# Final residual-sum and second layer-norm stage: sums and statistics redistributed across TensorE, VectorE, ScalarE and GpSimd

A Trainium2 kernel in raw Bass, reviewed for correctness before it was run.

## The reference

~~~python
import math
import jax, jax.numpy as jnp
from jax import lax
import numpy as np
D_MODEL = 1024
BATCH = 1
SEQ = 512
DEPTH = 1
D_A = D_MODEL
CONV_A_WIDTH = 3
D_R = (D_MODEL * 5) // 4
N_RG_BLOCKS = 10
RG_BLOCK = D_R // N_RG_BLOCKS
CONV_R_WIDTH = 4
RG_C = 8.0
SPLITS = (D_A, 2 * D_A, 3 * D_A, 3 * D_A + D_R, 3 * D_A + 2 * D_R, 3 * D_A + 2 * D_R + D_MODEL)
D_IN = 3 * D_A + 2 * D_R + 2 * D_MODEL
N_EXPERTS = 16
N_GROUPS = 4
EXPERTS_PER_GROUP = N_EXPERTS // N_GROUPS
TOP_K = 2
D_FF_EXPERT = D_MODEL // 2
DN_ALPHA = (2.0 * DEPTH) ** 0.25
DN_BETA = (8.0 * DEPTH) ** -0.25
LN_EPS = 1e-5
kernel_name = 'hybrid_conv_rglru_grouped_moe_deepnorm'
def layer_norm(x, g, b):
    xf = x.astype(jnp.float32)
    mu = jnp.mean(xf, axis=-1, keepdims=True)
    var = jnp.mean(jnp.square(xf - mu), axis=-1, keepdims=True)
    return ((xf - mu) * lax.rsqrt(var + LN_EPS) * g.astype(jnp.float32) + b.astype(jnp.float32)).astype(x.dtype)
def causal_dwconv(u, w):
    k_width = w.shape[0]
    s = u.shape[1]
    up = jnp.pad(u, ((0, 0), (k_width - 1, 0), (0, 0)))
    y = up[:, 0:s] * w[0]
    for k in range(1, k_width):
        y = y + up[:, k:k + s] * w[k]
    return y
def linear_recurrence(a, b):
    def combine(left, right):
        a_l, b_l = left
        a_r, b_r = right
        return a_r * a_l, a_r * b_l + b_r
    _, h = lax.associative_scan(combine, (a, b), axis=1)
    return h
def block_diag(u, w, bias):
    bsz, s, _ = u.shape
    ub = u.reshape(bsz, s, N_RG_BLOCKS, RG_BLOCK)
    return (jnp.einsum('bshi,hij->bshj', ub, w) + bias).reshape(bsz, s, D_R)
def shared_group_router(xt, w_router, b_router):
    logits = xt.astype(jnp.float32) @ w_router.astype(jnp.float32) + b_router.astype(jnp.float32)
    probs = jax.nn.softmax(logits, axis=-1)
    probs_g = probs.reshape(-1, N_GROUPS, EXPERTS_PER_GROUP)
    group_score = jnp.sum(lax.top_k(probs_g, TOP_K)[0], axis=-1)
    g_sel = jnp.argmax(group_score, axis=-1)
    in_group = jnp.take_along_axis(probs_g, g_sel[:, None, None], axis=1)[:, 0]
    vals, local = lax.top_k(in_group, TOP_K)
    vals = vals / jnp.sum(vals, axis=-1, keepdims=True)
    idx = g_sel[:, None] * EXPERTS_PER_GROUP + local
    return jnp.sum(jax.nn.one_hot(idx, N_EXPERTS, dtype=jnp.float32) * vals[..., None], axis=1)
def grouped_moe(x, w_router, b_router, w_gate, w_up, w_down):
    bsz, s, d = x.shape
    xt = x.reshape(bsz * s, d)
    gates = shared_group_router(xt, w_router, b_router).astype(x.dtype)
    out = jnp.zeros_like(xt)
    for e in range(N_EXPERTS):
        h = jax.nn.silu(xt @ w_gate[e]) * (xt @ w_up[e])
        out = out + gates[:, e:e + 1] * (h @ w_down[e])
    return out.reshape(bsz, s, d)
def setup_inputs(seed: int = 0) -> dict:
    key = jax.random.key(seed)
    ks = jax.random.split(key, 24)
    def nrm(k, shape, scale):
        return jax.random.normal(k, shape, jnp.float32) * scale
    u = jax.random.uniform(ks[10], (DEPTH, D_R), jnp.float32, minval=0.9, maxval=0.999)
    p = u ** (1.0 / RG_C)
    rg_lambda = jnp.log(p) - jnp.log1p(-p)
    return {
        'x': nrm(ks[0], (BATCH, SEQ, D_MODEL), 1.0),
        'w_in': nrm(ks[1], (DEPTH, D_MODEL, D_IN), D_MODEL ** -0.5),
        'conv_a_w': nrm(ks[2], (DEPTH, CONV_A_WIDTH, D_A), CONV_A_WIDTH ** -0.5),
        'w_branch_a': nrm(ks[3], (DEPTH, D_A, D_MODEL), DN_BETA * D_A ** -0.5),
        'conv_r_w': nrm(ks[4], (DEPTH, CONV_R_WIDTH, D_R), CONV_R_WIDTH ** -0.5),
        'conv_r_b': nrm(ks[5], (DEPTH, D_R), 0.01),
        'w_rg_a': nrm(ks[6], (DEPTH, N_RG_BLOCKS, RG_BLOCK, RG_BLOCK), RG_BLOCK ** -0.5),
        'b_rg_a': nrm(ks[7], (DEPTH, N_RG_BLOCKS, RG_BLOCK), 0.01),
        'w_rg_x': nrm(ks[8], (DEPTH, N_RG_BLOCKS, RG_BLOCK, RG_BLOCK), RG_BLOCK ** -0.5),
        'b_rg_x': nrm(ks[9], (DEPTH, N_RG_BLOCKS, RG_BLOCK), 0.01),
        'rg_lambda': rg_lambda,
        'w_branch_r': nrm(ks[11], (DEPTH, D_R, D_MODEL), DN_BETA * D_R ** -0.5),
        'w_out': nrm(ks[12], (DEPTH, D_MODEL, D_MODEL), DN_BETA * D_MODEL ** -0.5),
        'ln1_g': 1.0 + nrm(ks[13], (DEPTH, D_MODEL), 0.02),
        'ln1_b': nrm(ks[14], (DEPTH, D_MODEL), 0.02),
        'w_router': nrm(ks[15], (D_MODEL, N_EXPERTS), D_MODEL ** -0.5),
        'b_router': nrm(ks[16], (N_EXPERTS,), 0.01),
        'w_exp_gate': nrm(ks[17], (DEPTH, N_EXPERTS, D_MODEL, D_FF_EXPERT), D_MODEL ** -0.5),
        'w_exp_up': nrm(ks[18], (DEPTH, N_EXPERTS, D_MODEL, D_FF_EXPERT), D_MODEL ** -0.5),
        'w_exp_down': nrm(ks[19], (DEPTH, N_EXPERTS, D_FF_EXPERT, D_MODEL), DN_BETA * D_FF_EXPERT ** -0.5),
        'ln2_g': 1.0 + nrm(ks[20], (DEPTH, D_MODEL), 0.02),
        'ln2_b': nrm(ks[21], (DEPTH, D_MODEL), 0.02),
    }
def reference(x, w_in, conv_a_w, w_branch_a, conv_r_w, conv_r_b, w_rg_a, b_rg_a, w_rg_x, b_rg_x,
              rg_lambda, w_branch_r, w_out, ln1_g, ln1_b, w_router, b_router,
              w_exp_gate, w_exp_up, w_exp_down, ln2_g, ln2_b):
    for l in range(DEPTH):
        z = x @ w_in[l]
        h_a, b_a, c_a, x_r, y_r, g_a, g_r = jnp.split(z, SPLITS, axis=-1)
        ya = (b_a * causal_dwconv(c_a * h_a, conv_a_w[l])) @ w_branch_a[l]
        xc = causal_dwconv(x_r, conv_r_w[l]) + conv_r_b[l]
        r_gate = jax.nn.sigmoid(block_diag(xc, w_rg_a[l], b_rg_a[l]))
        i_gate = jax.nn.sigmoid(block_diag(xc, w_rg_x[l], b_rg_x[l]))
        log_a = -RG_C * r_gate.astype(jnp.float32) * jax.nn.softplus(-rg_lambda[l].astype(jnp.float32))
        a_t = jnp.exp(log_a)
        b_t = jnp.sqrt(-jnp.expm1(2.0 * log_a)) * (i_gate * xc).astype(jnp.float32)
        h_r = linear_recurrence(a_t, b_t).astype(x.dtype)
        yr = (h_r * jax.nn.gelu(y_r)) @ w_branch_r[l]
        merged = jax.nn.sigmoid(g_a) * ya + jax.nn.sigmoid(g_r) * yr
        x = layer_norm(DN_ALPHA * x + merged @ w_out[l], ln1_g[l], ln1_b[l])
        moe = grouped_moe(x, w_router, b_router, w_exp_gate[l], w_exp_up[l], w_exp_down[l])
        x = layer_norm(DN_ALPHA * x + moe, ln2_g[l], ln2_b[l])
    return x
_drawn_inputs = setup_inputs
def setup_inputs(seed=0):
    import zlib
    import numpy as np
    out = dict(_drawn_inputs(seed))
    spreads = {}
    factors = {'b_rg_a': 84.043, 'b_rg_x': 32.393, 'ln2_g': 25.722, 'ln2_b': 23.947, 'conv_r_b': 2.717}
    for name, (base, spread) in spreads.items():
        noise = np.random.default_rng([zlib.crc32(name.encode()), seed]).standard_normal(out[name].shape)
        drawn = base * np.exp(spread * noise) if base else spread * noise
        out[name] = __import__('jax').numpy.asarray(drawn.astype(out[name].dtype))
    for name, factor in factors.items():
        out[name] = (out[name] * factor).astype(out[name].dtype)
    return out
~~~

## The kernel before

This version passed the check below.

Parts that the change does not touch are left out, as marked.

~~~python
from contextlib import ExitStack
import concourse.bass as bass
from concourse import mybir
P = 128
F32 = mybir.dt.float32
F32R = mybir.dt.float32r
BF16 = mybir.dt.bfloat16
I32 = mybir.dt.int32
U32 = mybir.dt.uint32
ACT = mybir.ActivationFunctionType
ALU = mybir.AluOpType
AX = mybir.AxisListType.X
ds = bass.ds
KIB = 1024
LN_EPS = 1e-5
GELU_A = 0.044715
GELU_S = 2.0 * 0.7978845608028654
class Chain:
    def __init__(self, eng, sem):
        self.eng, self.sem, self.n = eng, sem, 0
    def link(self, ins):
        ins.then_inc(self.sem, 1)
# ... lines 23 to 30 left out
def trunk_moe(nc, x, w_in, conv_a_w, w_branch_a, conv_r_w, conv_r_b, w_rg_a, b_rg_a, w_rg_x, b_rg_x,
              rg_lambda, w_branch_r, w_out, ln1_g, ln1_b, w_router, b_router,
              w_exp_gate, w_exp_up, w_exp_down, ln2_g, ln2_b, out):
    _, S, D = x.shape
    DR = conv_r_b.shape[1]
    NE, DF = w_exp_gate.shape[1], w_exp_gate.shape[3]
    GRP = 4
    NG = NE // GRP
    KD, KR, KF = D // P, DR // P, DF // P
    TT = S // P
    ALPHA = 2.0 ** 0.25
    BLOCKS = NE + (2 * S - 1) // (P + 1)
    ROWS = 2 * S
    assert (S, D, DR, NE, DF) == (512, 1024, 1280, 16, 512)
    COL_H, COL_B, COL_C = 0, D, 2 * D
    COL_XR, COL_YR = 3 * D, 3 * D + DR
    COL_GA, COL_GR = 3 * D + 2 * DR, 4 * D + 2 * DR
    N_XR = 0
    N_A = N_XR + KR
    N_BA = N_A + 3 * KD
    N_YR = N_BA + KD
    N_GA = N_YR + KR
    N_GR = N_GA + KD
    N_BR = N_GR + KD
    N_O = N_BR + KD
    HALVES = 2
    SH = S // HALVES
    CHUNKS = HALVES * KD // 2
# ... lines 59 to 64 left out
    x1d = nc.dram_tensor("x1d", (S + P, D), F32, kind="Internal").ap()
    ys = nc.dram_tensor("ys", (ROWS + P, D), F32, kind="Internal").ap()
    tab = nc.dram_tensor("tab", (BLOCKS * P, 3), I32, kind="Internal").ap()
    with ExitStack() as ctx:
# ... lines 69 to 71 left out
        def sem(name):
            return ctx.enter_context(nc.semaphore(name))
# ... lines 74 to 167 left out
        AHEAD = 4
        held = [(xe_hi, xe_lo), (xe1_hi, xe1_lo)]
        pairs = [ctx.enter_context(nc.psum_tensor(f"ps{n}", [P, 2, S], F32)) for n in "CDAB"]
# ... lines 171 to 276 left out
        xe_l = sem("xe_l")
        silu_done = sem("silu_done")
        h_done = sem("h_done")
        h_t = sem("h_t")
        h_h = sem("h_h")
        h_l = sem("h_l")
        y_evac = sem("y_evac")
        y_stored = [sem(f"y_stored{p}") for p in range(2)]
        more_stored = sem("more_stored")
        ys_zeroed = sem("ys_zeroed")
        last_l = sem("last_l")
        last_listed = sem("last_listed")
        pre_done = sem("pre_done")
        first_in = sem("first_in")
        pair_in = sem("pair_in")
        y0_scaled = sem("y0_scaled")
        half_down = sem("half_down")
        got_again = sem("got_again")
        ln2_again = sem("ln2_again")
        again_done = sem("again_done")
        sum_done = sem("sum_done")
        ln2_landed = sem("ln2_landed")
        got = [sem(f"got{t}") for t in range(TT)]
        rstd_done = sem("rstd_done")
        row_scaled = sem("row_scaled")
        row_shifted = sem("row_shifted")
        out_ready = sem("out_ready")
        stored = sem("stored")
        C_CA = lambda k, j: k * KD + j
        C_CR = lambda k, j: 3 * KD + k * KR + j
        C_CB = 3 * KD + 4 * KR
        C_BA, C_BX, C_LAM = C_CB + KR, C_CB + 2 * KR, C_CB + 3 * KR
        C_G = C_LAM + KR
        C_BN = C_G + KD
        NROW = C_BN + KD
        X_SPLIT = (0, TT - 1)
        def x_parts(t):
            return t + sum(u < t for u in X_SPLIT)
        def x_cut(t, q):
            ks = slice(4 * q, 4 * q + 4) if t in X_SPLIT else slice(0, KD)
            banks = slice(q, q + 1) if t in X_SPLIT else slice(0, 2)
            return (psC[t % 2][:, banks, :].rearrange("p a (b c) -> p (a b) c", c=P),
                    xT_hi[:, ks, t * P:(t + 1) * P], xT_lo[:, ks, t * P:(t + 1) * P])
        block = ctx.enter_context(nc.Block())
        def load_expert(sp, b, s, expert=None, again=False):
            if again or b > 0:
                if s < 4:
                    sp.wait_ge(gu_lo, b * 4 + (s - 3))
                else:
                    sp.wait_ge(d_lo, b * 2 + (s - 5))
            if expert is not None:
                sp.wait_ge(gu_lo, 4 * NE)
            e = b if expert is None else expert
            w = (w_exp_gate, w_exp_up, w_exp_down)[s // 2]
            w = w[0, e] if isinstance(e, int) else w[0, ds(e, 1)].rearrange("a k n -> (a k) n")
# ... lines 332 to 340 left out
        def _(sp):
            def load_x(t):
                sp.dma_start(x1[:, t, :], x2[t * P:(t + 1) * P, :]).then_inc(x_landed[t], 16)
            def load(N, p, src, K=KD):
                if not (isinstance(N, int) and N < 2):
# ... lines 346 to 423 left out
            for t in range(TT - 1):
                sp.wait_ge(x1_done, t + 1)
                sp.dma_start(x1d[t * P:(t + 1) * P, :], x1[:, t, :]).then_inc(x1_stored, 16)
            load_expert(sp, 1, 2)
            sp.wait_ge(o_done, HALVES * TT)
# ... lines 429 to 431 left out
            sp.wait_ge(x1_done, TT)
            sp.dma_start(x1d[S - P:S, :], x1[:, TT - 1, :]).then_inc(x1_stored, 16)
            for s in range(4):
                load_expert(sp, 2, s)
# ... lines 436 to 444 left out
            def load_pair(t, landed):
                for n in range(2):
                    sp.dma_start(yg[n][t][:], ys[n * S + t * P:n * S + (t + 1) * P, :]).then_inc(landed, 16)
            def load_ln2(landed):
                for n, v in enumerate((ln2_g, ln2_b)):
                    sp.dma_start(ln2_gb[:, n, :], v.to_broadcast([P, D])).then_inc(landed, 16)
            sp.wait_ge(gu_used, 4 * NE - 2)
            sp.wait_ge(y_stored[0], (NE // 2 - 1) * 16)
# ... lines 453 to 461 left out
            with sp.If(more > 0):
                sp.wait_ge(d_used, 2 * NE)
                sp.wait_ge(ln2_landed, 32)
                with sp.Fori(0, more) as i:
                    e = sp.value_load(plan[0:1, ds(i, 1)], min_val=0, max_val=NE - 1)
# ... lines 467 to 472 left out
            for t in range(TT - 1):
                sp.wait_ge(row_shifted, t + 1)
                sp.dma_start(out2[t * P:(t + 1) * P, :], yg[0][t][:]).then_inc(stored, 16)
            for h in range(2):
                sp.wait_ge(out_ready, 1 + h)
                sp.dma_start(out2[S - P:S, h * S:(h + 1) * S], yg[0][TT - 1][:, h * S:(h + 1) * S]).then_inc(stored, 16)
            sp.wait_ge(stored, 16 * (TT + 1))
        @block.gpsimd
        def _(pool):
            nc.gpsimd.memset(ones[:], 1.0).then_inc(pool_step, 1)
            nc.gpsimd.memset(zero[:], 0.0).then_inc(pool_step, 1)
            nc.gpsimd.iota(iota_e[:], pattern=[[1, NE]], base=0, channel_multiplier=0,
                           allow_small_or_imprecise_dtypes=True).then_inc(pool_step, 1)
# ... lines 486 to 492 left out
            pool.wait_ge(masks, 2)
            nc.gpsimd.tensor_copy(before_b[:], before[:]).then_inc(masks, 1)
            nc.gpsimd.tensor_copy(ones_b[:], ones[:]).then_inc(masks, 1)
            for n in range(2):
                for q in range(2):
# ... lines 498 to 503 left out
            for q, row in enumerate((S, ROWS)):
                nc.gpsimd.iota(vacant[:, :, q], pattern=[[1, P]], base=row,
                               channel_multiplier=0).then_inc(masks, 1)
            nc.gpsimd.memset(vacant[:, :, 2], 0).then_inc(masks, 1)
            pool.wait_ge(masks, 13)
            pool.wait_ge(tile_done, 20)
# ... lines 510 to 521 left out
            def scatter(b, idx):
                pool.wait_ge(y0_scaled if b == 0 else y_evac, 1 if b == 0 else b * 2 + 2)
                pool.indirect_dma_start(out=ys, out_offset=bass.IndirectOffsetOnAxis(ap=idx, axis=0),
                                        in_=yb[b % 2][:], in_offset=None, bounds_check=ROWS - 1,
                                        oob_is_err=False).then_inc(y_stored[b % 2] if b < NE - 3 else more_stored, 16)
            pool.wait_ge(x1_stored, 16 * TT)
            for e in (1, 2):
                pool.wait_ge(pick_done, e)
                gather(e, pick0[:, e:e + 1])
            pool.wait_ge(dest_done, 1)
            for n in range(2):
                for t in range(TT):
                    if (n, t) == (0, 2):
                        pool.wait_ge(pick_done, 3)
                        pool.wait_ge(xe_t, 2)
                        gather(3, pick0[:, 3:4])
                    pool.indirect_dma_start(
                        out=tab, out_offset=bass.IndirectOffsetOnAxis(ap=dest[:, n, t:t + 1], axis=0),
                        in_=pick[:, n, t, :], in_offset=None).then_inc(scat, 16)
            pool.wait_ge(scat, 16 * 2 * TT)
            pool.dma_start(lists[:], tab.rearrange("(b p) w -> p b w", p=P)).then_inc(lists_landed, 16)
            pool.wait_ge(lists_landed, 16)
            for b in range(4, NE):
                pool.wait_ge(xe_t, b - 1)
                gather(b, lists[:, b, 0:1].bitcast(U32))
                if b >= 4:
                    scatter(b - 4, lists[:, b - 4, 1:2].bitcast(U32))
            for b in range(NE - 4, NE - 2):
                scatter(b, lists[:, b, 1:2].bitcast(U32))
            pool.wait_ge(first_in, 1)
            for t in range(1, TT):
                pool.wait_ge(got[t], 32)
                nc.gpsimd.tensor_tensor(yg[0][t][:], yg[0][t][:], yg[1][t][:], ALU.add).then_inc(pair_in, 1)
                pool.wait_ge(pair_in, t)
                nc.gpsimd.tensor_tensor(yg[0][t][:], yg[0][t][:], x1[:, t, :], ALU.add).then_inc(pre_done, 1)
            pool.wait_ge(plan_done, 2)
            more = pool.value_load(plan[0:1, 7:8], min_val=0, max_val=BLOCKS - NE)
            with pool.If(more > 0):
                with pool.Fori(0, more) as i:
                    pool.wait_ge(more_stored, i * 16 + 16)
                    pool.wait_ge(xe_t, i + NE)
                    pool.dma_start(cur[:], tab[ds(i * P + NE * P, P), :]).then_inc(cur_landed, 16)
                    pool.wait_ge(cur_landed, i * 16 + 16)
                    pool.sem_inc(pool_step, 1)
                    pool.indirect_dma_start(out=xe[0][:], out_offset=None, in_=x1d,
                                            in_offset=bass.IndirectOffsetOnAxis(ap=cur[:, 0:1].bitcast(U32), axis=0)
                                            ).then_inc(more_landed, 16)
                    pool.wait_ge(y_evac, i * 2 + (2 * NE + 2))
                    pool.sem_inc(pool_step, 1)
                    pool.indirect_dma_start(out=ys, out_offset=bass.IndirectOffsetOnAxis(ap=cur[:, 1:2].bitcast(U32),
                                                                                         axis=0),
                                            in_=yb[0][:], in_offset=None).then_inc(more_stored, 16)
            for t in range(TT - 1):
                pool.wait_ge(row_scaled, t + 1)
                nc.gpsimd.tensor_tensor(yg[0][t][:], yg[0][t][:], ln2_gb[:, 1, :], ALU.add).then_inc(row_shifted, 1)
        @block.tensor
        def _(pe):
            def x_back(t):
                pe.wait_ge(x_landed[t], 16)
# ... lines 581 to 613 left out
            pe.transpose(psB[0][:, 0:NROW], rows[0:NROW, :], ident[0:NROW, 0:NROW]).then_inc(chan_t, 1)
            def product(bank, stat, moving, K, ready=None):
                (s_hi, s_lo), (m_hi, m_lo) = stat, moving
                for k in range(K):
# ... lines 618 to 876 left out
                        mm = part(0, q, n)
                mm.then_inc(d_used, 1)
                pe.wait_ge(d_lo, NE * 2)
                for q in range(2):
                    mm = part(1, q, 0)
                mm.then_inc(half_down, 1)
                for q in range(2):
                    mm = part(1, q, 1)
                mm.then_inc(d_used, 1)
            gate_up(NE - 1, rows=held[1])
            down(NE - 2, parts=range(1))
            hidden_t(NE - 1)
            down(NE - 2, parts=range(1, 2))
            last_down()
            pe.wait_ge(plan_done, 2)
            more = pe.value_load(plan[0:1, 7:8], min_val=0, max_val=BLOCKS - NE)
            with pe.If(more > 0):
                pe.wait_ge(last_l, 4)
                with pe.Fori(0, more) as i:
                    rows_t(i + NE, 0, more_landed, i * 16 + 16)
                    gate_up(i + NE)
                    hidden_t(i + NE)
                    down(i + NE)
                pe.wait_ge(y_evac, (more + NE) * 2)
                pe.wait_ge(again_done, 2 * TT)
            def by_prev(t, h):
                for part in (prev_hi, prev_lo):
                    pe.matmul(pairs[t][:, h, :], prev_by[t][:], part[:, h * S:(h + 1) * S],
                              start=(part is prev_hi), stop=False)
            def own(t, h, row):
                pe.matmul(pairs[t][:, h, :], ident[:], row[:, h * S:(h + 1) * S], start=False, stop=False)
            def by_last(t, h):
                for part in (last_hi, last_lo):
                    mm = pe.matmul(pairs[t][:, h, :], last_by[:, t * P:(t + 1) * P], part[:, h * S:(h + 1) * S],
                                   start=False, stop=(part is last_lo))
                mm.then_inc(sum_done, 1)
            pe.wait_ge(last_listed, 2)
            for h in range(2):
                pe.wait_ge(last_l, 1 + h)
                by_prev(0, h)
            pe.wait_ge(first_in, 1)
            for h in range(2):
                own(0, h, yg[0][0])
                pe.wait_ge(last_l, 3 + h)
                by_last(0, h)
            for t in range(1, TT):
                for h in range(2):
                    by_prev(t, h)
                for h in range(2):
                    pe.wait_ge(pre_done, t)
                    own(t, h, yg[0][t])
                    by_last(t, h)
        @block.scalar
        def _(act):
            A = nc.scalar.activation
            def hi(N, p, K=KD, first=False):
                n, half = N
                act.wait_ge(w_landed[p], half * 16 + 16)
                if not first:
                    act.wait_ge(tile_done, n - 1)
                A(whi[p][:, 0:K, :], wst[p][:, 0:K, :], ACT.Copy).then_inc(w_hi, 1)
            for t in range(TT):
                for q in range(1 + (t in X_SPLIT)):
                    act.wait_ge(xt_t, x_parts(t) + q + 1)
                    turned, x_hi, _ = x_cut(t, q)
                    A(x_hi, turned, ACT.Copy).then_inc(xt_hi, 1)
                if t == 1:
                    act.wait_ge(first_landed, 16)
                    A(whi[0][:, 0:KD // 2, :], wst[0][:, 0:KD // 2, :], ACT.Copy).then_inc(first_hi, 1)
                    act.wait_ge(w_landed[0], 16)
                    A(whi[0][:, KD // 2:KD, :], wst[0][:, KD // 2:KD, :], ACT.Copy).then_inc(w_hi, 1)
            hi((1, 0), 1, first=True)
            act.wait_ge(chan_ready, 1)
# ... lines 950 to 958 left out
            def rg_round(j, p, first=False):
                j, half = j
                act.wait_ge(rg_landed[p], half * 32 + 32)
                if not first:
                    act.wait_ge(rg_done, j - 1)
                A(rg_hi[p][:], rg_st[p][:], ACT.Copy).then_inc(rgw_hi, 1)
            def xc_round(j, p, first=False):
                act.wait_ge(xc_done, j + 1)
                if not first:
                    act.wait_ge(rg_done, j)
                A(xc_hi[:], xc[p][:], ACT.Copy).then_inc(xc_h, 1)
            def sigmoids(j, p, first=False):
                act.wait_ge(rg_done, j + 1)
                if not first:
                    act.wait_ge(ix_done, j - 1)
                A(_tile(zbuf, j), psB[0], ACT.Sigmoid, bias=_col(chan, C_BA, j))
                A(ig[p][:], psB[1], ACT.Sigmoid, bias=_col(chan, C_BX, j)).then_inc(gate_done, 1)
            rg_round((0, 0), 0, first=True)
            rg_round((1, 0), 1, first=True)
# ... lines 978 to 992 left out
            QC = KR * S // 4
            zf = zbuf[:].rearrange("p j s -> p (j s)")
            tf = tbuf[:].rearrange("p j s -> p (j s)")
            def gated_conv(i, first=False):
                for q in range(2):
                    j, m = 2 * i + q, 3 * q
                    N = lambda n: (6 * i + (N_A + m + n), 3 * i + (N_A + m + n) // 2)
                    act.wait_ge(tile_done, 6 * i + (N_A + m + 1))
                    if not (first and q == 0):
                        act.wait_ge(v_done, j)
                    A(tmp[0][:], ps6[m], ACT.Copy).then_inc(c_read, 1)
                    if not (first and q == 0):
                        hi(N(2), m % 2)
                    hi(N(3), (m + 1) % 2)
                    act.wait_ge(v_done, j + 1)
                    if not (first and q == 0):
                        act.wait_ge(u_done, j)
                    A(tmp[2][:], tmp[1][:], ACT.Identity, bias=0.0, scale=_col(chan, C_CA(2, 0), j)).then_inc(t_start, 1)
                    if q == 0:
                        A(tf[:, ds(i * QC, QC)], zf[:, ds(i * QC, QC)], ACT.Tanh, scale=-0.5)
                        A(zf[:, ds(i * QC, QC)], zf[:, ds(i * QC, QC)], ACT.Exp).then_inc(a_done, 1)
                    hi(N(4), m % 2)
                    act.wait_ge(u_done, j + 1)
                    A(_tile(u_hi, j), tmp[3][:], ACT.Copy).then_inc(u_h, 1)
            hi((N_A + 2, (N_A + 2) // 2), 0)
            act.wait_ge(ix_done, KR)
# ... lines 1019 to 1024 left out
            with act.Fori(0, KD // 2) as i:
                for p in range(2):
                    act.wait_ge(tile_done, 2 * i + (N_BA + p + 1))
                    A(_tile(ya, 2 * i + p), psA[p], ACT.Copy).then_inc(ya_done, 1)
                    hi((2 * i + (N_BA + p + 2), i + (N_BA + p + 2) // 2), p)
                    if p == 0:
# ... lines 1031 to 1033 left out
            with act.Fori(0, KR // 2) as i:
                for p in range(2):
                    j = 2 * i + p
                    act.wait_ge(tile_done, 2 * i + (N_YR + p + 1))
                    act.wait_ge(hg_done, 2 * i)
                    A(yr[p][:], psB[p], ACT.Copy).then_inc(y_sq, 1)
                    hi((2 * i + (N_YR + p + 2), i + (N_YR + p + 2) // 2), p)
                    act.wait_ge(y_q, j + 1)
                    A(tmp[2][:], tmp[1][:], ACT.Sigmoid, scale=GELU_S * GELU_A).then_inc(y_sig, 1)
            def hg_round(j):
                act.wait_ge(hg_done, j + 1)
                A(_tile(hg_hi, j), _tile(ibuf, j), ACT.Copy).then_inc(hg_h, 1)
            act.wait_ge(hg_done, KR)
            with act.Fori(0, KD // 2) as i:
# ... lines 1048 to 1063 left out
            def o_round(c):
                h, q = c // (KD // 2), c % (KD // 2)
                act.wait_ge(o_landed[c % 3], c // 3 * 16 + 16)
                if c == CHUNKS // 2:
                    act.wait_ge(tile_done, N_O)
                    act.wait_ge(mf_done, KD)
                A(o_hi[h][:, 2 * q:2 * q + 2, :], o_st[c % 3][:], ACT.Copy).then_inc(o_h, 1)
            for j in range(KD):
                if j + 2 < KD:
                    hi((N_BR + j + 2, (N_BR + j + 2) // 2), j % 2, K=KR)
                act.wait_ge(mf_done, j + 1)
                A(_tile(mg_hi, j), tmp[1][:], ACT.Copy).then_inc(mg_h, 1)
                if j in (3, 4, 5, 6):
                    o_round(j - 3)
            def e_round(b, s, first=False):
                act.wait_ge(e_landed[s], b * 16 + 16)
                if not first:
                    if s < 4:
                        act.wait_ge(gu_used, b * 4 + (s - 3))
                    else:
                        act.wait_ge(d_used, b * 2 + (s - 5))
                A(ehi[s][:], est[s][:], ACT.Copy).then_inc(gu_hi if s < 4 else d_hi, 1)
            act.wait_ge(mg_l, KD)
            def rT_copy(t, halves=(0, 1)):
                lo, n = 4 * halves[0], 4 * len(halves)
                A(x1T[:, t, lo:lo + n], out_ps[t][:, halves[0]:halves[-1] + 1, :].rearrange("p a (k c) -> p (a k) c", c=P),
                  ACT.Copy).then_inc(x1T_done, 1)
            def std(t):
                act.wait_ge(var_done, t + 1)
                A(st1[:, t, 15:16], st1[:, t, 14:15], ACT.Sqrt).then_inc(std_done, 1)
            o_round(4)
# ... lines 1095 to 1123 left out
            def rows_round(b, p=0):
                act.wait_ge(xe_t, b + 1)
                act.wait_ge(gu_used, b * 4 - 4)
                A(held[p][0][:], psC[0][:].rearrange("p a (k c) -> p (a k) c", c=P), ACT.Copy).then_inc(xe_h, 1)
            def rows_half(q):
                A(xe_hi[:, 4 * q:4 * q + 4], psC[0][:, q, :].rearrange("p (k c) -> p k c", c=P), ACT.Copy
# ... lines 1130 to 1135 left out
            def hidden_round(b, first=False):
                act.wait_ge(h_t, b + 1)
                if not first:
                    act.wait_ge(d_used, b * 2)
                A(hT_hi[:], psC[1][:, 0, :].rearrange("p (k c) -> p k c", c=P), ACT.Copy).then_inc(h_h, 1)
            def y_out(b, s):
                act.wait_ge(d_used, b * 2 + 2)
# ... lines 1143 to 1152 left out
            def turn(b):
# ... lines 1154 to 1163 left out
                if b == 2:
                    act.wait_ge(lists_landed, 16)
                    act.wait_ge(y_evac, 2)
                    A(yb[0][:], yb[0][:], ACT.Copy, scale=lists[:, 0, 2:3].bitcast(F32)).then_inc(y0_scaled, 1)
                for s in range(2):
                    y_out(b - 1, s)
# ... lines 1170 to 1173 left out
            act.wait_ge(xe_t, 2)
            A(xe1_hi[:], psC[0][:].rearrange("p a (k c) -> p (a k) c", c=P), ACT.Copy).then_inc(xe_h, 1)
            silu(0, first=True)
            e_round(1, 2)
# ... lines 1178 to 1182 left out
            act.wait_ge(xe_t, 3)
            A(xe_hi[:], psC[0][:].rearrange("p a (k c) -> p (a k) c", c=P), ACT.Copy).then_inc(xe_h, 1)
            e_round(2, 2)
            e_round(2, 3)
# ... lines 1187 to 1189 left out
            for s in range(2):
                act.wait_ge(d_used, 2)
                A(yb[0][:, s * DF:(s + 1) * DF], psB[s], ACT.Copy).then_inc(y_evac, 1)
            for b in range(2, NE - 2):
                turn(b)
# ... lines 1195 to 1206 left out
            act.wait_ge(e_landed[4], NE * 16)
            A(dl_hi[0][:], est[4][:], ACT.Copy).then_inc(d_hi, 1)
            act.wait_ge(e_landed[5], NE * 16)
            A(dl_hi[1][:], est[5][:], ACT.Copy).then_inc(d_hi, 1)
            act.wait_ge(h_t, NE)
            act.wait_ge(y_stored[0], (NE // 2 - 1) * 16)
            A(h15_hi[:], psC[1][:, 0, :].rearrange("p (k c) -> p k c", c=P), ACT.Copy).then_inc(h_h, 1)
            for s in range(2):
                act.wait_ge(d_used, (NE - 1) * 2)
                A(prev_hi[:, s * DF:(s + 1) * DF], psB[s], ACT.Copy, scale=lists[:, NE - 2, 2:3].bitcast(F32)).then_inc(y_evac, 1)
            act.wait_ge(more_stored, 16)
            for s in range(2):
                if s == 0:
                    act.wait_ge(half_down, 1)
                else:
                    act.wait_ge(d_used, NE * 2)
                A(last_hi[:, s * DF:(s + 1) * DF], psA[s], ACT.Copy, scale=lists[:, NE - 1, 2:3].bitcast(F32)).then_inc(y_evac, 1)
            act.wait_ge(plan_done, 2)
            more = act.value_load(plan[0:1, 7:8], min_val=0, max_val=BLOCKS - NE)
            with act.If(more > 0):
                act.wait_ge(pre_done, TT - 1)
                act.wait_ge(first_in, 1)
                with act.Fori(0, more) as i:
                    b = i + NE
                    for s in range(4):
                        e_round(b, s)
                    rows_round(b)
                    silu(b)
                    for s in range(2):
                        e_round(b, 4 + s)
                    hidden_round(b)
                    act.wait_ge(d_used, b * 2 + 2)
                    act.wait_ge(more_stored, i * 16 + 16)
                    A(yb[0][:], pairs[3][:].rearrange("p a s -> p (a s)"), ACT.Copy,
                      scale=lists[:, ds(b, 1), 2].bitcast(F32)).then_inc(y_evac, 2)
            for t in range(TT):
                _std(act, TT + t, var_done, std_done, stat, t % 2, 1)
                if t < TT - 1:
                    act.wait_ge(rstd_done, t + 1)
                    A(yg[0][t][:], yg[0][t][:], ACT.Copy, scale=stat[:, 38 + t % 2:39 + t % 2]).then_inc(row_scaled, 1)
        @block.vector
        def _(dve):
            V = nc.vector
            chain = Chain(dve, dve_step)
            def lo(N, p, K=KD):
                dve.wait_ge(w_hi, N + 1)
                V.tensor_tensor(wlo[p][:, 0:K, :], wst[p][:, 0:K, :], whi[p][:, 0:K, :],
                                ALU.subtract).then_inc(w_lo, 1)
            for t in range(TT):
                for q in range(1 + (t in X_SPLIT)):
                    dve.wait_ge(xt_hi, x_parts(t) + q + 1)
                    turned, x_hi, x_lo = x_cut(t, q)
                    V.tensor_tensor(x_lo, turned, x_hi, ALU.subtract).then_inc(xt_lo, 1)
                if t == 1:
                    dve.wait_ge(first_hi, 1)
                    V.tensor_tensor(wlo[0][:, 0:KD // 2, :], wst[0][:, 0:KD // 2, :], whi[0][:, 0:KD // 2, :],
                                    ALU.subtract).then_inc(first_lo, 1)
                    dve.wait_ge(w_hi, 1)
                    V.tensor_tensor(wlo[0][:, KD // 2:KD, :], wst[0][:, KD // 2:KD, :], whi[0][:, KD // 2:KD, :],
                                    ALU.subtract).then_inc(w_lo, 1)
            dve.wait_ge(chan_t, 1)
            V.tensor_copy(chan[:, 0:NROW], psB[0][:, 0:NROW]).then_inc(chan_ready, 1)
            lo(1, 1)
            e, s1, s2, acc = (decay[:, n, :] for n in (2, 3, 4, 5))
            TERMS = 8
# ... lines 1272 to 1331 left out
            QC = KR * S // 4
# ... lines 1333 to 1335 left out
            def gated_conv(i):
                for q in range(2):
                    j, m = 2 * i + q, 3 * q
                    N = 6 * i + (N_A + m)
# ... lines 1340 to 1430 left out
            def e_rest(b, s):
                if s < 4:
                    dve.wait_ge(gu_hi, b * 4 + (s + 1))
                else:
                    dve.wait_ge(d_hi, b * 2 + (s - 3))
                V.tensor_tensor(elo[s][:], est[s][:], ehi[s][:], ALU.subtract).then_inc(gu_lo if s < 4 else d_lo, 1)
            def residual(h, t):
                row = x1[:, t, h * S:(h + 1) * S]
                dve.wait_ge(o_done, h * TT + t + 1)
                V.scalar_tensor_tensor(row, row, ALPHA, out_ps[t][:, h, :], ALU.mult, ALU.add).then_inc(r_done, 1)
                dve.wait_ge(r_done, h * TT + t + 1)
                V.bn_stats(st1[:, t, 6 * h:6 * h + 6], row).then_inc(stats_done, 1)
            def norm(t):
                dve.wait_ge(stats_done, TT + t + 1)
                chain.link(V.bn_aggr(st1[:, t, 12:14], st1[:, t, 0:12].rearrange("p (a c) -> p a c", c=6)))
                V.tensor_scalar(st1[:, t, 14:15], st1[:, t, 13:14], LN_EPS, 0.25, ALU.add, ALU.mult).then_inc(var_done, 1)
                dve.wait_ge(std_done, t + 1)
                chain.link(V.reciprocal(st1[:, t, 16:17], st1[:, t, 15:16]))
# ... lines 1449 to 1460 left out
            def spread_half(t, h, done):
# ... lines 1462 to 1465 left out
                V.scalar_tensor_tensor(x1[:, t, cols], x1[:, t, cols], st1[:, t, 18:19], ln1_gb[1][:, cols],
                                       ALU.mult, ALU.add).then_inc(done, 1)
            def moments(halves, u, at_h=0):
                for h, half in enumerate(halves, at_h):
                    V.bn_stats(stat[:, 12 * u + 6 * h:12 * u + 6 * h + 6], half).then_inc(stats_done, 1)
            def variance(u, n, count, eps=LN_EPS):
                dve.wait_ge(stats_done, count)
                for v in range(u, u + n):
# ... lines 1474 to 1476 left out
                for v in range(u, u + n):
                    ins = V.tensor_scalar(stat[:, 28 + v:29 + v], stat[:, 25 + 2 * v:26 + 2 * v], eps, 0.25,
                                          ALU.add, ALU.mult)
                ins.then_inc(var_done, 1)
            def rstd(u, n, count):
                dve.wait_ge(std_done, count)
# ... lines 1483 to 1488 left out
                chain.link(V.reciprocal(stat[:, 38 + u:38 + u + n], stat[:, 34 + u:34 + u + n]))
            def centred(row, src, u, gb):
                chain.link(V.scalar_tensor_tensor(row, src, stat[:, 24 + 2 * u:25 + 2 * u], gb[:, 0, :],
                                                  ALU.subtract, ALU.mult))
            def scaled(row, u, gb, cols):
                V.scalar_tensor_tensor(row[:, cols], row[:, cols], stat[:, 38 + u:39 + u], gb[:, 1, cols],
                                       ALU.mult, ALU.add).then_inc(out_ready, 1)
# ... lines 1496 to 1694 left out
            def remainder(ps, e, y_hi, y_lo, s, count):
                dve.wait_ge(y_evac, count)
                half = slice(s * DF, (s + 1) * DF)
                V.scalar_tensor_tensor(y_lo[:, half], ps[s], lists[:, e, 2:3].bitcast(F32),
                                       y_hi[:, half], ALU.mult, ALU.subtract).then_inc(last_l, 1)
            def placed(e, token, tail, out):
                chain.link(V.tensor_copy(token, lists[:, e, 0:1]))
# ... lines 1702 to 1714 left out
                            ALU.subtract).then_inc(h_l, 1)
            dve.wait_ge(got[0], 32)
            chain.link(V.tensor_tensor(yg[0][0][:], yg[0][0][:], yg[1][0][:], ALU.add))
            V.tensor_tensor(yg[0][0][:], yg[0][0][:], x1[:, 0, :], ALU.add).then_inc(first_in, 1)
            for s in range(2):
                remainder(psB, NE - 2, prev_hi, prev_lo, s, NE * 2 - 3 + s)
            for s in range(2):
                remainder(psA, NE - 1, last_hi, last_lo, s, NE * 2 - 1 + s)
            dve.wait_ge(plan_done, 2)
            more = dve.value_load(plan[0:1, 7:8], min_val=0, max_val=BLOCKS - NE)
            with dve.If(more > 0):
                with dve.Fori(0, more) as i:
                    b = i + NE
                    for s in range(4):
                        e_rest(b, s)
                    rows_rest(b)
                    hidden(b)
                    e_rest(b, 4)
                    e_rest(b, 5)
                    hidden_rest(b)
                dve.wait_ge(got_again, 2 * TT * 16)
                for t in range(TT):
                    V.tensor_tensor(yg[0][t][:], yg[0][t][:], yg[1][t][:], ALU.add).then_inc(again_done, 1)
                dve.wait_ge(again_done, TT)
                for t in range(TT):
                    V.tensor_tensor(yg[0][t][:], yg[0][t][:], x1[:, t, :], ALU.add).then_inc(again_done, 1)
                dve.wait_ge(ln2_again, 32)
            def summed(t):
                for h in range(2):
                    dve.wait_ge(sum_done, 2 * t + h + 1)
                    moments([pairs[t][:, h, :]], t % 2, h)
                variance(t % 2, 1, 2 * TT + 2 * t + 2, LN_EPS / ALPHA ** 2)
            for t in range(TT):
                row = yg[0][t]
                if t >= 2:
                    dve.wait_ge(row_scaled, t - 1)
                summed(t)
                if t == 0:
                    dve.wait_ge(ln2_landed, 32)
                centred(row[:], pairs[t][:].rearrange("p a s -> p (a s)"), t % 2, ln2_gb)
                rstd(t % 2, 1, TT + 1 + t)
                if t < TT - 1:
                    dve.sem_inc(rstd_done, 1)
                else:
                    for h in range(2):
                        scaled(row, t % 2, ln2_gb, slice(h * S, (h + 1) * S))
def _halves(row, S):
    return [row[:, h * S:(h + 1) * S] for h in range(2)]
def _std(act, count, var_done, std_done, stat, u, n):
    act.wait_ge(var_done, count + 1)
    act.activation(stat[:, 30 + u:30 + u + n], stat[:, 28 + u:28 + u + n], ACT.Sqrt).then_inc(std_done, 1)
def _tile(buf, j):
    if isinstance(j, int):
        return buf[:, j, :]
    return buf[:, ds(j, 1), :].rearrange("p a s -> p (a s)")
def _col(buf, c0, j):
    if isinstance(j, int):
        return buf[:, c0 + j:c0 + j + 1]
    return buf[:, ds(j + c0, 1)]
_INS = ["x", "w_in", "conv_a_w", "w_branch_a", "conv_r_w", "conv_r_b", "w_rg_a", "b_rg_a", "w_rg_x",
        "b_rg_x", "rg_lambda", "w_branch_r", "w_out", "ln1_g", "ln1_b", "w_router", "b_router",
        "w_exp_gate", "w_exp_up", "w_exp_down", "ln2_g", "ln2_b"]
def kernel(**inputs):
    import numpy as _np
    import concourse.bacc as _bacc
    from concourse import mybir as _mybir
    from concourse.bass_utils import run_bass_kernel_spmd as _run
    nc = _bacc.Bacc("TRN2", target_bir_lowering=False, num_devices=1)
    arrays, args = {}, []
    for name in _INS:
        a = _np.ascontiguousarray(inputs[name])
        arrays[f"in_{name}_dram"] = a
        args.append(nc.dram_tensor(f"in_{name}_dram", a.shape, _mybir.dt.from_np(a.dtype), kind="ExternalInput").ap())
    shape = inputs["x"].shape
    args.append(nc.dram_tensor("out_dram", shape, _mybir.dt.float32, kind="ExternalOutput").ap())
# ... lines 1790 to 1793 left out
~~~

## The change

The change shortens the kernel's tail by balancing the last residual sum and layer norm over four engines. VectorE adds row tile 0 into its PSUM sum, so TensorE need not wait for that row. TensorE adds `x1` for the last tile through the identity, which saves a GpSimd add. ScalarE computes tile 1's sum and centred sum of squares with two accumulating passes over `pairs[1]`, while VectorE centres that tile and starts the statistics of tile 2.

~~~diff
--- before.py
+++ after.py
@@ -297,8 +297,11 @@
         sum_done = sem("sum_done")
         ln2_landed = sem("ln2_landed")
         got = [sem(f"got{t}") for t in range(TT)]
         rstd_done = sem("rstd_done")
+        row_added = sem("row_added")
+        row_summed = sem("row_summed")
+        mean_done = sem("mean_done")
         row_scaled = sem("row_scaled")
         row_shifted = sem("row_shifted")
         out_ready = sem("out_ready")
         stored = sem("stored")
@@ -550,11 +553,13 @@
                 scatter(b, lists[:, b, 1:2].bitcast(U32))
             pool.wait_ge(first_in, 1)
             for t in range(1, TT):
                 pool.wait_ge(got[t], 32)
-                nc.gpsimd.tensor_tensor(yg[0][t][:], yg[0][t][:], yg[1][t][:], ALU.add).then_inc(pair_in, 1)
-                pool.wait_ge(pair_in, t)
-                nc.gpsimd.tensor_tensor(yg[0][t][:], yg[0][t][:], x1[:, t, :], ALU.add).then_inc(pre_done, 1)
+                nc.gpsimd.tensor_tensor(yg[0][t][:], yg[0][t][:], yg[1][t][:], ALU.add
+                                        ).then_inc(pair_in if t < TT - 1 else pre_done, 1)
+                if t < TT - 1:
+                    pool.wait_ge(pair_in, t)
+                    nc.gpsimd.tensor_tensor(yg[0][t][:], yg[0][t][:], x1[:, t, :], ALU.add).then_inc(pre_done, 1)
             pool.wait_ge(plan_done, 2)
             more = pool.value_load(plan[0:1, 7:8], min_val=0, max_val=BLOCKS - NE)
             with pool.If(more > 0):
                 with pool.Fori(0, more) as i:
@@ -897,9 +902,9 @@
                     gate_up(i + NE)
                     hidden_t(i + NE)
                     down(i + NE)
                 pe.wait_ge(y_evac, (more + NE) * 2)
-                pe.wait_ge(again_done, 2 * TT)
+                pe.wait_ge(again_done, 2 * TT - 1)
             def by_prev(t, h):
                 for part in (prev_hi, prev_lo):
                     pe.matmul(pairs[t][:, h, :], prev_by[t][:], part[:, h * S:(h + 1) * S],
                               start=(part is prev_hi), stop=False)
@@ -913,16 +918,16 @@
             pe.wait_ge(last_listed, 2)
             for h in range(2):
                 pe.wait_ge(last_l, 1 + h)
                 by_prev(0, h)
-            pe.wait_ge(first_in, 1)
             for h in range(2):
-                own(0, h, yg[0][0])
                 pe.wait_ge(last_l, 3 + h)
                 by_last(0, h)
             for t in range(1, TT):
                 for h in range(2):
                     by_prev(t, h)
+                    if t == TT - 1:
+                        own(t, h, x1[:, t, :])
                 for h in range(2):
                     pe.wait_ge(pre_done, t)
                     own(t, h, yg[0][t])
                     by_last(t, h)
@@ -1238,10 +1243,19 @@
                     act.wait_ge(d_used, b * 2 + 2)
                     act.wait_ge(more_stored, i * 16 + 16)
                     A(yb[0][:], pairs[3][:].rearrange("p a s -> p (a s)"), ACT.Copy,
                       scale=lists[:, ds(b, 1), 2].bitcast(F32)).then_inc(y_evac, 2)
+            def along_row(func, **terms):
+                A(yg[1][1][:], pairs[1][:].rearrange("p a s -> p (a s)"), func, **terms).then_inc(row_summed, 1)
             for t in range(TT):
+                if t == 1:
+                    act.wait_ge(mean_done, 1)
+                    act.wait_ge(row_summed, 1)
+                    along_row(ACT.Square, bias=stat[:, 41:42], accum_out=stat[:, 42:43])
                 _std(act, TT + t, var_done, std_done, stat, t % 2, 1)
+                if t == 0:
+                    act.wait_ge(sum_done, 4)
+                    along_row(ACT.Copy, accum_out=stat[:, 40:41])
                 if t < TT - 1:
                     act.wait_ge(rstd_done, t + 1)
                     A(yg[0][t][:], yg[0][t][:], ACT.Copy, scale=stat[:, 38 + t % 2:39 + t % 2]).then_inc(row_scaled, 1)
         @block.vector
@@ -1735,30 +1749,56 @@
                 dve.wait_ge(got_again, 2 * TT * 16)
                 for t in range(TT):
                     V.tensor_tensor(yg[0][t][:], yg[0][t][:], yg[1][t][:], ALU.add).then_inc(again_done, 1)
                 dve.wait_ge(again_done, TT)
-                for t in range(TT):
+                for t in range(TT - 1):
                     V.tensor_tensor(yg[0][t][:], yg[0][t][:], x1[:, t, :], ALU.add).then_inc(again_done, 1)
+                dve.wait_ge(again_done, 2 * TT - 1)
                 dve.wait_ge(ln2_again, 32)
-            def summed(t):
-                for h in range(2):
-                    dve.wait_ge(sum_done, 2 * t + h + 1)
-                    moments([pairs[t][:, h, :]], t % 2, h)
-                variance(t % 2, 1, 2 * TT + 2 * t + 2, LN_EPS / ALPHA ** 2)
-            for t in range(TT):
-                row = yg[0][t]
-                if t >= 2:
-                    dve.wait_ge(row_scaled, t - 1)
-                summed(t)
-                if t == 0:
-                    dve.wait_ge(ln2_landed, 32)
-                centred(row[:], pairs[t][:].rearrange("p a s -> p (a s)"), t % 2, ln2_gb)
+            def half_sum(t, h):
+                dve.wait_ge(sum_done, 2 * t + h + 1)
+                moments([pairs[t][:, h, :]], t % 2, h)
+            def spread_of(t, counted):
+                variance(t % 2, 1, 2 * TT + 2 * counted, LN_EPS / ALPHA ** 2)
+            def first_pass(t):
+                centred(yg[0][t][:], pairs[t][:].rearrange("p a s -> p (a s)"), t % 2, ln2_gb)
+            def factor(t):
                 rstd(t % 2, 1, TT + 1 + t)
-                if t < TT - 1:
-                    dve.sem_inc(rstd_done, 1)
-                else:
-                    for h in range(2):
-                        scaled(row, t % 2, ln2_gb, slice(h * S, (h + 1) * S))
+            for h in range(2):
+                half = slice(h * S, (h + 1) * S)
+                dve.wait_ge(sum_done, h + 1)
+                V.tensor_tensor(pairs[0][:, h, :], pairs[0][:, h, :], yg[0][0][:, half], ALU.add).then_inc(row_added, 1)
+                dve.wait_ge(row_added, h + 1)
+                moments([pairs[0][:, h, :]], 0, h)
+            spread_of(0, 1)
+            dve.wait_ge(ln2_landed, 32)
+            first_pass(0)
+            factor(0)
+            dve.sem_inc(rstd_done, 1)
+            dve.wait_ge(row_summed, 1)
+            V.tensor_scalar(stat[:, 41:42], stat[:, 40:41], -1.0 / D, None, ALU.mult).then_inc(mean_done, 1)
+            chain.link(V.tensor_scalar(stat[:, 26:27], stat[:, 40:41], 1.0 / D, None, ALU.mult))
+            first_pass(1)
+            dve.wait_ge(row_scaled, 1)
+            half_sum(2, 0)
+            dve.wait_ge(row_summed, 2)
+            V.tensor_scalar(stat[:, 29:30], stat[:, 42:43], 0.25 / D, 0.25 * LN_EPS / ALPHA ** 2, ALU.mult, ALU.add
+                            ).then_inc(var_done, 1)
+            half_sum(2, 1)
+            factor(1)
+            dve.sem_inc(rstd_done, 1)
+            spread_of(2, 2)
+            first_pass(2)
+            factor(2)
+            dve.sem_inc(rstd_done, 1)
+            dve.wait_ge(row_scaled, 2)
+            for h in range(2):
+                half_sum(3, h)
+            spread_of(3, 3)
+            first_pass(3)
+            factor(3)
+            for h in range(2):
+                scaled(yg[0][3], 1, ln2_gb, slice(h * S, (h + 1) * S))
 def _halves(row, S):
     return [row[:, h * S:(h + 1) * S] for h in range(2)]
 def _std(act, count, var_done, std_done, stat, u, n):
     act.wait_ge(var_done, count + 1)
~~~

## The check

The check is the build for the chip, then a run in the instruction-level simulator with its race detector on. The run must end, and the outputs must be finite and agree with the reference within bounds. The ways it can end:

A. it passes
B. a data race: two accesses to the same memory (SBUF, PSUM or DRAM) that nothing orders, a PSUM bank conflict among them
C. a semaphore race: a wait that different increments can meet, or an increment or clear that is not ordered with a wait and can change what the wait sees
D. deadlock or hang: instructions wait on each other for ever, whether the build finds the cycle, the simulator stops, or the run times out
E. NaN or inf turns up in an output or on the way
F. wrong values: finite, but they differ from the reference by more than the check allows
G. a read of memory that was never written or still holds another tile's data, or an access out of bounds
H. the build refuses the kernel: no space, an operand or instruction that the hardware rules do not allow, or a check of the builder such as low-precision accumulation
I. the chip stops the program with an error

## The review, before the run

**Semaphore counts.**
- `pre_done` still reaches 3: tiles 1 and 2 after the `x1` add, tile 3 after the pair add.
- `again_done` reaches 4 + 3 = 7, matching `2 * TT - 1` on both PE and DVE.
- `stats_done` starts at 8. Tiles 0, 2 and 3 bring it to 10, 12 and 14, matching `2 * TT + 2 * counted` with 1, 2, 3.
- `var_done` goes 5, 6, 7, 8. The 6 comes from the direct write of `stat[:, 29:30]`, and `_std` waits for 5 to 8 in that order.
- `std_done` is awaited at 5 to 8. `rstd_done` gets three increments for three waits.

**Deadlock.** ACT's Copy pass needs `sum_done` 4, which comes from PE without help from the tail. DVE signals `rstd_done` 1 before it waits on `row_summed` 1. `mean_done` precedes the Square pass, which gives `row_summed` 2. DVE then signals `var_done` 6. No cycle.

**Row 0.** PE no longer waits on `first_in`. DVE writes `yg[0][0]` before the `remainder` calls that raise `last_l`. PE waits for `last_l` before `sum_done`, and DVE waits for that. Engines finish in order, and the older code relies on this too (`sigmoids` increments only on its second ACTIVATE). The PSUM add has one PSUM input, and `row_added` orders it before `bn_stats`.

**Tile 3.** `own(t, h, x1[:, t, :])` follows that bank's `start=True` matmul. PE has by then seen `pre_done` 2, and Pool had waited for `x1_stored`, so `x1` is final. The repeat path omits the same add.

**Scratch `yg[1][1]`.** Pool's read precedes `pre_done` 1, then PE's sum, then `sum_done` 4, then ACT's write. The second ACT write waits for `row_summed` 1.

**`stat` reuse.** Column 38 is rewritten after `row_scaled` 1, and column 39 after `row_scaled` 2. Columns 40 to 42 are ordered by `row_summed` and `mean_done`. The declaration of `stat` is not shown; old use reached column 39, so its width is a small open risk.

**Numerics.** Bias `-sum/D`, then the Square sum times `0.25 / D` plus `0.25 * LN_EPS / ALPHA ** 2`, equals the old quarter of variance plus eps. Centring uses `stat[:, 26:27]`, the right slot for `u = 1`.

**Least trusted place: two engines on `pairs[1]`.** DVE runs:
- `V.tensor_scalar(stat[:, 41:42], ...).then_inc(mean_done, 1)`
- the mean into `stat[:, 26:27]`
- `first_pass(1)`, which reads both banks of `pairs[1]`

ACT runs `along_row(ACT.Square, ...)`, which reads the same two banks on the same partitions. Its waits are `mean_done` 1 and `row_summed` 1. Both can be met before `first_pass(1)` starts. DVE does not wait for `row_summed` 2 until after `first_pass(1)`, so neither read is ordered before the other.

Approximate timing supports an overlap. After `row_summed` 1, DVE spends about 0.2 µs on the two small ops. It then reads 1024 PSUM elements for about 1.2 µs, ending near 1.4 µs. If `rstd_done` is already set, ACT scales row 0 for about 1 µs and starts Square near 1.0 to 1.1 µs.

Both accesses are reads, so byte values alone show no conflict. The Trainium skill's PSUM page, however, says two engines may not touch one bank and quadrant at once. It explicitly counts a ScalarE read against a VectorE read as a collision, with wrong data for the readers. The visible older code hands a bank from ACT to DVE through a semaphore, as in `remainder` after `y_evac`. A detector that applies the bank rule reports this pair. One that only compares reads with writes lets it through, and that is the main doubt.

The fix is to raise `mean_done` only after `first_pass(1)` has completed, or to make DVE wait for `row_summed` 2 before `first_pass(1)`.

Chances: A 34%, B 52%, C 2%, D 2%, E 1%, F 2%, G 1%, H 5%, I 1%.

Forecast: B

## The result

The version failed with a data race.

~~~text
PsumBankConflict: PSUM bank conflict (core 0): DVE READ(psD) and the earlier Activation READ(psD) both use PSUM bank 2, partitions 0-31, and nothing orders them: the earlier instruction is Activation instruction #434 and engine DVE is only synchronized with Activation instructions through #432. Two engines may not access one 2048-byte PSUM bank within the same 32-partition quadrant at the same time, reads included and whether or not their bytes overlap (here partitions 0-127 on Activation and 0-127 on DVE): the bank is one single-ported RAM per partition and the hardware does not arbitrate. On trn2 the NEFF runs to completion and NRT reports TRAINIUM_NC_ERROR_TYPE_PSUM_COLLISION (NRT_EXEC_COMPLETED_WITH_ERR, code 1004), a colliding read can return corrupted data and a colliding Activation or DVE write is mostly dropped; measured for every pairing of a PE write, an Activation read or write and a DVE read or write in one block, clean across quadrants and across banks. Order the two with a semaphore wait, or put them on different banks. (neuron-cc's scheduler fences such pairs, in a pass concourse does not run; Tile serializes the accesses to each PSUM bank.)
Prior Instruction I-5024 : ACT Activation wait:S[row_summed]>=1 out=[dt.float32@yg11_225_set:[[1024, 128], [1, 1024]], dt.float32@stat_95_set+42:[[48, 128], [1, 1]]] in=[dt.float32@psD_set:[[1024, 128], [1, 1024]], dt.float32@stat_95_set+41:[[48, 128], [1, 1]], 1, 0] func=ActivationFunctionType.Square  update:S[row_summed]++1
Current Instruction I-6287 : DVE TensorScalarPtr wait:S[dve_step]>=180 out=[dt.float32@yg01_221_set:[[1024, 128], [1, 1024]]] in=[dt.float32@psD_set:[[1024, 128], [1, 1024]], dt.float32@stat_95_set+26:[[48, 128], [1, 1]], dt.float32@ln2_gb_205_set:[[2048, 128], [1, 1024]]] op0=AluOpType.subtract reverse0=False op1=AluOpType.mult reverse1=False apply_transpose=False is_tensor_scalar_addr=False is_scalar_tensor_tensor=True is_tensor_tensor_scan=False negate_second_output=False  update:S[dve_step]++1
~~~

## The repair

A later version passed the same check. Against the failing version:

~~~diff
--- before.py
+++ after.py
@@ -1238,29 +1238,29 @@
                     rows_round(b)
                     silu(b)
                     for s in range(2):
                         e_round(b, 4 + s)
                     hidden_round(b)
                     act.wait_ge(d_used, b * 2 + 2)
                     act.wait_ge(more_stored, i * 16 + 16)
                     A(yb[0][:], pairs[3][:].rearrange("p a s -> p (a s)"), ACT.Copy,
                       scale=lists[:, ds(b, 1), 2].bitcast(F32)).then_inc(y_evac, 2)
-            def along_row(func, **terms):
-                A(yg[1][1][:], pairs[1][:].rearrange("p a s -> p (a s)"), func, **terms).then_inc(row_summed, 1)
+            def along_row(src, func, **terms):
+                A(yg[1][1][:], src, func, **terms).then_inc(row_summed, 1)
             for t in range(TT):
                 if t == 1:
                     act.wait_ge(mean_done, 1)
                     act.wait_ge(row_summed, 1)
-                    along_row(ACT.Square, bias=stat[:, 41:42], accum_out=stat[:, 42:43])
+                    along_row(yg[1][1][:], ACT.Square, bias=stat[:, 41:42], accum_out=stat[:, 42:43])
                 _std(act, TT + t, var_done, std_done, stat, t % 2, 1)
                 if t == 0:
                     act.wait_ge(sum_done, 4)
-                    along_row(ACT.Copy, accum_out=stat[:, 40:41])
+                    along_row(pairs[1][:].rearrange("p a s -> p (a s)"), ACT.Copy, accum_out=stat[:, 40:41])
                 if t < TT - 1:
                     act.wait_ge(rstd_done, t + 1)
                     A(yg[0][t][:], yg[0][t][:], ACT.Copy, scale=stat[:, 38 + t % 2:39 + t % 2]).then_inc(row_scaled, 1)
         @block.vector
         def _(dve):
             V = nc.vector
             chain = Chain(dve, dve_step)
             def lo(N, p, K=KD):
                 dve.wait_ge(w_hi, N + 1)
~~~

## Why

**The fault.** The change makes ScalarE a second reader of `pairs[1]`. In the version before, VectorE alone read that sum in the layer-norm tail. Two of the accesses to it now have no order between them:
- On ACT: `along_row(ACT.Square, bias=stat[:, 41:42], accum_out=stat[:, 42:43])`. In the failing version `along_row` reads `pairs[1][:].rearrange("p a s -> p (a s)")`.
- On DVE: `first_pass(1)`, which calls `centred` on the same tensor.

**Matching the message.** `pairs` is created over the names "CDAB", so `pairs[1]` is psD. It holds 2 × 512 fp32 per partition, which is 4096 bytes or two banks; the tool reports bank 2. The prior instruction is `func=ActivationFunctionType.Square` with `stat_95_set+41` as bias and `+42` as accumulator output. The current one reads psD, `stat_95_set+26` and `ln2_gb`, and writes `yg01`. That is `first_pass(1)`.

**Why nothing orders them.**
1. ACT's Copy pass over `pairs[1]` raises `row_summed` to 1. DVE passes `dve.wait_ge(row_summed, 1)`. This orders the Copy before `first_pass(1)`, and it is the last ACT event DVE waits for before that pass.
2. DVE writes `stat[:, 41:42]` and raises `mean_done`. It then writes `stat[:, 26:27]` and issues `first_pass(1)`.
3. ACT's waits directly before Square are for `mean_done` 1 and `row_summed` 1. Neither says anything about `first_pass(1)`, which follows the `mean_done` increment in DVE's program.
4. Square raises `row_summed` to 2, but `dve.wait_ge(row_summed, 2)` stands after `first_pass(1)`. ACT's next wait on DVE, for `var_done` 6 in `_std`, stands after Square.

So neither engine is held behind the other. This agrees with the tool's statement that DVE is synchronized only through #432 while Square is #434. Both accesses are reads, but the rule applied is per bank and quadrant, reads included.

**The repair.** `along_row` now takes its source as an argument. The line that cures the fault is `along_row(yg[1][1][:], ACT.Square, ...)`. Square reads the SBUF copy that the Copy pass has just written, so it no longer touches psD. The one remaining ACT read of `pairs[1]` in the tail, the Copy pass, was already ordered before `first_pass(1)` by `row_summed` 1.

The new read of `yg[1][1]` is covered by the existing `act.wait_ge(row_summed, 1)`, which waits for the Copy to finish. Both the copy and psD are fp32 in the tool's listing, so Square gets the same values. It writes in place over the tile it reads, and that result is scratch. This removes the conflicting access, so it is a cure and not a silenced check.

The changed signature and the Copy call with `pairs[1]` passed explicitly only carry the argument; the Copy does what it did before. No DVE, PE or Pool line changed, and no wait was added. The later version passed, so the rest of the redistribution, including its numerics, met the check.

Making DVE wait for `row_summed` 2 before `first_pass(1)` would also order the pair, at the price of serializing the two passes (not run).

**Not settled.** The message prints no times, so it does not show whether the two reads would overlap, or for how long. It shows only that nothing prevents it.

## On a chip

It can do harm on a chip whenever the two reads overlap in time. The Trainium skill's PSUM page reports that a ScalarE read against a VectorE read of one bank and quadrant raises `PSUM_COLLISION`, ends with status 1004 and mostly gives the readers wrong data. That this kernel's two reads would meet on a chip is not shown by any run.

## The review in hindsight

The review was right on letter and place. The deciding step was to list what each side waits for around `pairs[1]`: "Both can be met before `first_pass(1)` starts. DVE does not wait for `row_summed` 2 until after `first_pass(1)`, so neither read is ordered before the other." It then applied the bank rule to two reads instead of dismissing them as harmless.

The timing paragraph is the weakest part of the argument. It had DVE start its read first and ACT join near 1.0 µs, whereas the tool names the Activation read as the earlier of the two. The message gives no times, so the overlap estimate is neither confirmed nor refuted, and it was not needed; the missing order was enough.

The 34% on A came mainly from doubt whether the detector counts reads against reads. The tool's text answers that: "reads included".

## What to carry to other kernels

When a change gives a PSUM tensor a second reader on another engine, check read against read per bank and quadrant, not only reads against writes. For each such pair, look on the second engine, before its access, for a wait that can be met only once the first engine's access has completed; a semaphore raised before the access, as `mean_done` is here, does not order it. If one engine has already copied the data to SBUF, letting its later passes read the copy removes the pair; those passes must still wait for the copy to complete, which the existing wait for `row_summed` 1 does here.
